# A change to a kernel

A Trainium2 kernel in Tile. Each change is traced through the code before it is run; then its result is given, and at the end why.

## The inputs

From the reference program:

~~~python
D_MODEL = 1024
BATCH = 1
SEQ = 256
DEPTH = 2
CHUNK = 64
Q_BLOCK = 128
SSD_HEADS = 8
SSD_HEAD_DIM = 64
SSD_WIDTH = SSD_HEADS * SSD_HEAD_DIM
SSD_GROUPS = 2
SSD_STATE = 128
SSD_CONV = 4
SSD_CHUNK = CHUNK
DIFF_HEADS = 4
DIFF_HEAD_DIM = 64
DIFF_V_DIM = 2 * DIFF_HEAD_DIM
DIFF_WIDTH = DIFF_HEADS * DIFF_V_DIM
ROT_DIM = DIFF_HEAD_DIM // 4
ROPE_THETA = 500000.0
MIX_WIDTH = SSD_WIDTH + DIFF_WIDTH
CONV_CH = SSD_WIDTH + 2 * SSD_GROUPS * SSD_STATE
QK_WIDTH = DIFF_HEADS * 2 * DIFF_HEAD_DIM
IN_SPLITS = (SSD_WIDTH, SSD_WIDTH + CONV_CH, SSD_WIDTH + CONV_CH + SSD_HEADS,
             SSD_WIDTH + CONV_CH + SSD_HEADS + QK_WIDTH,
             SSD_WIDTH + CONV_CH + SSD_HEADS + 2 * QK_WIDTH)
IN_COLS = SSD_WIDTH + CONV_CH + SSD_HEADS + 2 * QK_WIDTH + DIFF_WIDTH
D_FF = 2816
FFN_RES_WEIGHT = 0.5
DEEPNORM_ALPHA = (2 * DEPTH) ** 0.25
DEEPNORM_BETA = (8 * DEPTH) ** -0.25
N_SUB = 3
LN_EPS = 1e-5
~~~

The reference program's inputs, by name, type and shape:

~~~text
x: float32 [1, 256, 1024]
c: float32 [1, 1024]
positions: int32 [1, 256]
w_ada: float32 [2, 1024, 9216]
b_ada: float32 [2, 9216]
w_ffn_in: float32 [2, 2, 1024, 5632]
w_ffn_out: float32 [2, 2, 2816, 1024]
w_in: float32 [2, 1024, 3080]
conv_w: float32 [2, 4, 1024]
conv_b: float32 [2, 1024]
dt_bias: float32 [2, 8]
a_log: float32 [2, 8]
d_skip: float32 [2, 8]
ssd_norm_w: float32 [2, 512]
diff_lambda: float32 [2, 4, 64]
subln_w: float32 [2, 128]
w_out: float32 [2, 1024, 1024]
ln_g: float32 [2, 3, 1024]
ln_b: float32 [2, 3, 1024]
~~~

## The kernel

This version passes the check below. Parts that the changes do not touch are left out, as marked.

~~~python
import math
from contextlib import ExitStack
import numpy as np
import concourse.bass as bass
import concourse.tile as tile
from concourse import mybir
from concourse.masks import make_identity
from concourse._compat import with_exitstack
F32 = mybir.dt.float32
F32R = mybir.dt.float32r
I32 = mybir.dt.int32
AF = mybir.ActivationFunctionType
ALU = mybir.AluOpType
AX = mybir.AxisListType
PSUM = bass.MemoryType.PSUM
P = 128
D = 1024
KT = D // P
SEQ = 256
T = SEQ // P
DEPTH = 2
DFF = 2816
BC = 256
NB = DFF // BC
N_SUB = 3
ALPHA = (2 * DEPTH) ** 0.25
EPS = 1e-5
HEADS = 8
HD = 64
CHUNK = 64
ROPE_THETA = 500000.0
# ... lines 32 to 39 stand in the diff
    ctx: ExitStack,
    tc: tile.TileContext,
    x_in: bass.AP,
    c_in: bass.AP,
    positions: bass.AP,
    w_ada: bass.AP,
    b_ada: bass.AP,
    w_ffn_in: bass.AP,
# ... lines 48 to 61 left out
):
    nc = tc.nc
    V, S, G, PE = nc.vector, nc.scalar, nc.gpsimd, nc.tensor
    cp = ctx.enter_context(tc.tile_pool(name="cp", bufs=1))
    wp = ctx.enter_context(tc.tile_pool(name="wp", bufs=NW))
    rp = ctx.enter_context(tc.tile_pool(name="rp", bufs=NRAW))
    hp = ctx.enter_context(tc.tile_pool(name="hp", bufs=NDEF + LAG))
    tp = ctx.enter_context(tc.tile_pool(name="tp", bufs=2))
    sm = ctx.enter_context(tc.tile_pool(name="sm", bufs=3))
    pacc = ctx.enter_context(tc.tile_pool(name="pacc", bufs=2, space=PSUM))
    pgu = ctx.enter_context(tc.tile_pool(name="pgu", bufs=2, space=PSUM))
    pms = ctx.enter_context(tc.tile_pool(name="pms", bufs=2, space=PSUM))
    def wtile(shape, name, dt=F32):
        return wp.tile([P] + list(shape), dt, tag="w", name=name)
    def mps(name):
        return pms.tile([P, 512], F32, tag="ms", name=name)
    def gps(name):
        return pgu.tile([P, 512], F32, tag="gu", name=name)
    def aps(name):
        return pacc.tile([P, D], F32, tag="acc", name=name)
    def f(ap):
        return ap.bitcast(F32)
    def mm3(o, lh, ll, rh, rl, first, last):
        PE.matmul(o, lhsT=lh, rhs=rh, start=first, stop=False)
        PE.matmul(o, lhsT=lh, rhs=rl, start=False, stop=False)
        PE.matmul(o, lhsT=ll, rhs=rh, start=False, stop=last)
    def split(src, hi, lo):
        S.copy(hi, src)
        V.tensor_tensor(lo, src, f(hi), op=ALU.subtract)
    ident = cp.tile([P, P], F32, name="ident")
    make_identity(nc, ident)
    ones = cp.tile([P, P], F32, name="ones")
    G.memset(ones, 1.0)
    tri = cp.tile([P, P], F32, name="tri")
    G.affine_select(out=tri, in_=ones, compare_op=ALU.is_ge, fill=0.0, base=0,
                    pattern=[[1, P]], channel_multiplier=-1)
    gtm = cp.tile([P, P], F32, name="gtm")
    G.affine_select(out=gtm, in_=ones, compare_op=ALU.is_gt, fill=0.0, base=0,
                    pattern=[[-1, P]], channel_multiplier=1)
    neghalf = cp.tile([P, 16], F32, name="neghalf")
    G.memset(neghalf, -0.5)
    xs = cp.tile([P, T, D], F32, name="xs")
    uH = cp.tile([P, T, KT, P], F32R, name="uH")
    uL = cp.tile([P, T, KT, P], F32R, name="uL")
    def rstd(ms, n, name):
        r = sm.tile([P, 16], F32, tag="rs", name=name)
        G.tensor_tensor(r[:, :n], ms, neghalf[:, :n], op=ALU.pow)
        return r
    items = []
    pos = {"load": 0, "hi": 0, "lo": 0}
    raws, tiles, done = {}, {}, {}
    late = []
    def plan(kind, key, src):
        done[kind, key] = 2 * len(items) + 2
        items.append((kind, key, src))
    def issue_loads(upto):
        while pos["load"] < min(upto, len(items)):
            kind, key, src = items[pos["load"]]
            shape = [P, KT, BC] if kind == "cols" else [P, 2, D]
            raw = rp.tile(shape, F32, tag="raw", name=f"raw_{key}")
# ... lines 122 to 127 stand in the diff
        return raws[i][:, 4 * h:4 * h + 4, :] if kind == "cols" else raws[i][:, h, :]
    def hi_step():
# ... lines 130 to 136 stand in the diff
        hi = wtile(shape, f"h{key}_{h}", F32R)
        lo = wtile(shape, f"l{key}_{h}", F32R)
        tiles.setdefault((kind, key), []).append((hi, lo))
        S.copy(hi, raw_half(n))
        pos["hi"] += 1
        return True
    def hi(n):
        for _ in range(n):
            if pos["hi"] >= 2 * len(items) or pos["hi"] >= 2 * pos["load"] or not hi_step():
                return
    def step(n=1):
        for _ in range(n):
            k = pos["lo"]
            if k >= 2 * len(items):
                return
# ... lines 152 to 160 stand in the diff
                ht, lt = tiles[kind, key][h]
                V.tensor_tensor(lt, raw_half(k), f(ht), op=ALU.subtract)
            pos["lo"] += 1
            if h == 1:
                issue_loads(i + 1 + NRAW)
    def upto(kind, key):
        step(done[kind, key] - pos["lo"])
    def take(kind, key):
        upto(kind, key)
        return tiles.pop((kind, key))
    def flush():
        while late:
            late.pop(0)()
    cT = cp.tile([P, KT], F32, name="cT")
    bcol = []
    def setup_cond():
        crow = tp.tile([KT, P], F32, tag="row8", name="crow", bufs=1)
        nc.sync.dma_start(crow, c_in.rearrange("o (k p) -> (o k) p", p=P))
        brs = []
        for l in range(DEPTH):
            br = tp.tile([72, P], F32, tag=f"brow{l}", name=f"br{l}", bufs=1)
            brs.append(br)
            nc.sync.dma_start(br, b_ada[l].rearrange("(r p) -> r p", p=P))
        for t in range(T):
            nc.sync.dma_start(xs[:, t, :], x_in[0, t * P:(t + 1) * P, :])
        issue_loads(NRAW)
        pc = mps("pc")
        PE.transpose(pc[:, :KT], crow, ident[:KT, :KT])
        S.activation(cT, pc[:, :KT], AF.Silu)
        for l in range(DEPTH):
            pb = mps(f"pb{l}")
            PE.transpose(pb[:, :72], brs[l], ident[:72, :72])
            bt = cp.tile([P, 72], F32, name=f"bcol{l}")
# ... lines 194 to 201 stand in the diff
        return [(l, 3 * s + 2, q) for q in range(4)]
    def ada_step(key, raw, k):
        l, ch, q = key
        kt = 2 * q + k
        s, w = divmod(ch, 3)
        if kt == 0:
            adas[l, ch] = wtile([D], f"ada{l}_{ch}")
            if w == 2:
                G.memset(adas[l, ch], 0.0)
                nc.sync.dma_start(adas[l, ch][0:1, :], b_ada[l, ch * D:(ch + 1) * D].unsqueeze(0))
        acc = adas[l, ch]
        if kt == 0 and w < 2:
            V.tensor_scalar(acc, raw, cT[:, 0:1], None, op0=ALU.mult)
        else:
# ... lines 216 to 221 stand in the diff
            gr = wtile([D], f"gate{l}_{s}")
            gates[l, s] = gr
            half = 1.0 if s == 1 else 0.5
            for h in range(2):
                pp = mps(f"pg{l}_{s}_{h}")
# ... lines 227 to 320 stand in the diff
                fn()
        return gap
    H1 = lambda: hi(1)
    H2 = lambda: hi(2)
    ST = lambda: step(1)
    def form_a(o, t, w):
        for kt in range(KT):
            wh, wl = w[kt // 4]
            mm3(o, uH[:, t, kt, :], uL[:, t, kt, :], wh[:, kt % 4, :], wl[:, kt % 4, :], kt == 0, kt == KT - 1)
    def form_b(o, w, j):
        sl = slice(j * P, (j + 1) * P)
        for kt in range(KT):
            wh, wl = w[kt // 4]
            mm3(o, wh[:, kt % 4, sl], wl[:, kt % 4, sl], uH[:, :, kt, :], uL[:, :, kt, :], kt == 0, kt == KT - 1)
    class Ffn:
        def __init__(self, l, s, ada):
# ... lines 337 to 341 left out
            self.ada = list(ada)
        def plan_in(self, b):
            plan("cols", f"g{self.nm}_{b}", self.win[:, b * BC:(b + 1) * BC])
            plan("cols", f"u{self.nm}_{b}", self.win[:, DFF + b * BC:DFF + (b + 1) * BC])
        def plan_out(self, b):
            plan("rows", f"o{self.nm}_{b}", self.wout[b * BC:(b + 1) * BC, :])
        def plan(self):
            for b in range(NA):
                self.plan_in(b)
        def plan_rest(self):
            n = NB - NA - 1
            for b in range(NA, NB):
                self.plan_in(b)
                if b == NA:
                    for k in range(NA):
                        self.plan_out(k)
                else:
                    self.plan_out(b - 1)
                i = b - NA
                m = len(self.ada)
                lo_, hi_ = m * min(i, n) // n, m * min(i + 1, n) // n
                for a in self.ada[lo_:hi_]:
                    plan_ada(*a)
                self.mark = getattr(self, "mark", {})
                self.mark[b] = 2 * len(items)
            self.plan_out(NB - 1)
        def weights(self, b):
            return take("cols", f"g{self.nm}_{b}"), take("cols", f"u{self.nm}_{b}")
# ... lines 370 to 372 left out
        def evac(self, o, name):
            sg = tp.tile([P, BC], F32, tag="sg", name="sg" + name)
            S.activation(sg, o[:, 0:BC], AF.Silu)
# ... lines 376 to 378 left out
        def mm_a(self, t, b):
            if b not in self.wa:
                self.wa[b] = self.weights(b)
            o = gps(f"oa{self.nm}_{t}{b}")
# ... lines 383 to 385 left out
        def evac_a(self, t, b):
            self.oa[t, b] = self.evac(self.oa[t, b], f"a{self.nm}_{t}{b}")
        def turn_a(self, t, b):
            hf = self.oa.pop((t, b))
# ... lines 390 to 392 left out
            pt = mps(f"ph{self.nm}_{t}{b}")
            for j in range(2):
                PE.transpose(pt[:, j * P:(j + 1) * P], hf[:, j * P:(j + 1) * P], ident)
            ptv = pt[:, 0:BC].rearrange("p (j c) -> p j c", j=2)
            split(ptv, hH[:, :, t * P:(t + 1) * P], hL[:, :, t * P:(t + 1) * P])
        def start(self):
            for b in range(NA):
# ... lines 400 to 406 stand in the diff
                self.wos[b] = take("rows", f"o{self.nm}_{b}")
# ... lines 408 to 414 stand in the diff
        def out_both(self, b, j):
            self.out_mm(0, b, j)
            if b < NB - NDEF:
                self.out_mm(1, b, j)
        def rest(self, nxt):
            w0 = self.mark[NA]
            seq = [(1, b) for b in range(NA)]
            ev = [(0, b) for b in range(1, NA)] + seq
            prev = (0, 0)
            for i, (t, b) in enumerate(seq):
                self.mm_a(t, b)
                self.turn_a(*prev)
                self.evac_a(*ev[i])
                prev = ev[i]
                step((w0 - pos["lo"]) * (i + 1) // (len(seq) + 1))
                flush()
            for e in ev[len(seq):]:
                self.turn_a(*prev)
                self.evac_a(*e)
# ... lines 434 to 436 left out
            upto("rows", f"o{self.nm}_{0}")
# ... lines 438 to 440 left out
            rows = None
            for b in range(NA, NB):
                step(self.mark[b] - pos["lo"])
                w = self.weights(b)
                self.htile(b)
                if b == NB - 1:
                    rows = ln_rows(self.l, self.s)
                    target = done["rows", f"o{self.nm}_{b}"] + (4 if nxt else 0)
                else:
                    target = self.mark[b + 1]
                for j in range(2):
                    step((target - pos["lo"] + 1 - j) // (2 - j))
                    o = gps(f"ob{self.nm}_{b}{j}")
                    form_b(o[:, 0:BC], w[0], j)
                    form_b(o[:, BC:2 * BC], w[1], j)
                    self.out_both(b - 1, j)
                    hf = self.evac(o, f"b{self.nm}_{b}{j}")
# ... lines 458 to 468 stand in the diff
                return
            finish(self.l, self.s, 0, self.accs[0], rows, gaps({0: [H2], 1: [H1], 2: [ST], 3: [ST], 4: [ST], 5: [ST]}))
            nxt.start()
            finish(self.l, self.s, 1, self.accs[1], rows, gaps(nxt.gap1()))
    inv2pi = 1.0 / (2.0 * math.pi)
    cs_t = cp.tile([P, T, 2, 8], F32, name="cs_t")
    lam_t = cp.tile([P, DEPTH], F32, name="lam_t")
    nega = cp.tile([P, DEPTH * HEADS], F32, name="nega")
    dtb = cp.tile([P, DEPTH * HEADS], F32, name="dtb")
    dsk = cp.tile([P, DEPTH * HEADS], F32, name="dsk")
    def setup_mixer():
        inv = np.float32(ROPE_THETA) ** (-np.arange(8, dtype=np.float32) * np.float32(2.0) / np.float32(16))
        posi = sm.tile([P, T], I32, tag="posi", name="posi", bufs=1)
        for t in range(T):
            nc.sync.dma_start(posi[:, t:t + 1], positions[0:1, t * P:(t + 1) * P].rearrange("o p -> p o"))
        posf = sm.tile([P, T], F32, tag="posf", name="posf", bufs=1)
        V.tensor_copy(posf, posi)
        ang = sm.tile([P, T, 8], F32, tag="ang", name="ang", bufs=1)
        for j in range(8):
            V.tensor_scalar(ang[:, :, j], posf, float(inv[j]), None, op0=ALU.mult)
        MAGIC = 12582912.0
        kk = sm.tile([P, T, 8], F32, tag="kk", name="kk", bufs=1)
        V.tensor_scalar(kk, ang, inv2pi, None, op0=ALU.mult)
        V.tensor_scalar(kk, kk, MAGIC, None, op0=ALU.add)
        V.tensor_scalar(kk, kk, MAGIC, None, op0=ALU.subtract)
        c1 = 6.28125
        c2 = float(np.float32(np.float32((2 * math.pi - c1) * 2 ** 20).astype(np.int32)) / 2 ** 20)
        c3 = 2 * math.pi - c1 - c2
        for cc in (c1, c2, c3):
            V.scalar_tensor_tensor(ang, kk, -cc, ang, op0=ALU.mult, op1=ALU.add)
        V.tensor_scalar(ang, ang, 3.1415925, -3.1415925, op0=ALU.min, op1=ALU.max)
        S.activation(cs_t[:, :, 1, :], ang, AF.Sin)
        sh = sm.tile([P, T, 8], F32, tag="sh", name="sh", bufs=1)
        S.activation(sh, ang, AF.Sin, scale=0.5)
        V.tensor_tensor(sh, sh, sh, op=ALU.mult)
        V.tensor_scalar(cs_t[:, :, 0, :], sh, -2.0, 1.0, op0=ALU.mult, op1=ALU.add)
        nc.sync.dma_start(nega, a_log.rearrange("l h -> (l h)").partition_broadcast(P))
        nc.sync.dma_start(dtb, dt_bias.rearrange("l h -> (l h)").partition_broadcast(P))
        nc.sync.dma_start(dsk, d_skip.rearrange("l h -> (l h)").partition_broadcast(P))
        lt = wtile([DEPTH * 2, 2, 64], "dl")
        nc.sync.dma_start(lt.rearrange("p a b d -> p (a b d)"),
                          diff_lambda.rearrange("l r d -> (l r d)").partition_broadcast(P))
        S.activation(nega, nega, AF.Exp)
        V.tensor_scalar(nega, nega, -1.0, None, op0=ALU.mult)
        V.tensor_scalar(dsk, dsk, 0.5, None, op0=ALU.mult)
        V.tensor_tensor(lt[:, :, 0, :], lt[:, :, 0, :], lt[:, :, 1, :], op=ALU.mult)
        le = sm.tile([P, DEPTH * 2], F32, tag="le", name="le", bufs=1)
        V.tensor_reduce(le, lt[:, :, 0, :], axis=AX.X, op=ALU.add)
        S.activation(le, le, AF.Exp)
        for l in range(DEPTH):
            li = 0.8 - 0.6 * math.exp(-0.3 * l)
            V.tensor_tensor(lam_t[:, l:l + 1], le[:, 2 * l + 1:2 * l + 2], le[:, 2 * l:2 * l + 1], op=ALU.subtract)
# ... lines 521 to 527 stand in the diff
            self.qk = None
        def plan_cols(self, key, c0):
            plan("cols", key + self.nm, self.win[:, c0:c0 + BC])
        def plan(self):
# ... lines 532 to 543 stand in the diff
                plan("rows", f"w{q}{self.nm}", self.wo2d[q * 256:(q + 1) * 256, :])
        def proj(self, i, t):
            o = gps(f"oqk{self.nm}_{t}{i}")
            for j in range(2):
                k = 2 * i + j
                if k not in self.w:
                    self.w[k] = take("cols", f"qk{k}{self.nm}")
                form_a(o[:, j * BC:(j + 1) * BC], t, self.w[k])
            self.o[i, t] = o
        def evac(self, i, t):
            S.copy(self.qk[i][:, t, :], self.o.pop((i, t)))
        def start(self):
            self.qk = [wtile([T, 512], f"qk{self.nm}_{i}") for i in range(2)]
            for i in range(2):
                self.proj(i, 0)
        def gap1(self):
            return {1: [H1], 2: [lambda: self.evac(0, 0)], 3: [ST], 4: [ST]}
        def rest(self, nxt):
            mixer(self, nxt)
    def mixer(mx_, nxt):
        l, qk, nm = mx_.l, mx_.qk, mx_.nm
# ... lines 565 to 567 left out
        cvr = tp.tile([40, P], F32, tag="cvr", name="cvr" + nm, bufs=1)
        nc.sync.dma_start(cvr[0:32, :], conv_w[l].rearrange("i (c p) -> (i c) p", p=P))
        nc.sync.dma_start(cvr[32:40, :], conv_b[l].rearrange("(c p) -> c p", p=P))
        wdt = sm.tile([P, KT, HEADS], F32, tag="wdt", name="wdt" + nm, bufs=1)
        nc.sync.dma_start(wdt, win[:, DT0:DT0 + HEADS].rearrange("(k p) c -> p k c", p=P))
        snw = tp.tile([P, 512], F32, tag="snw", name="snw" + nm, bufs=1)
        nc.sync.dma_start(snw, ssd_norm_w[l].partition_broadcast(P))
        sbw = tp.tile([P, P], F32, tag="sbw", name="sbw" + nm, bufs=1)
        nc.sync.dma_start(sbw, subln_w[l].partition_broadcast(P))
        qkT = [wtile([4, SEQ], f"qkT{nm}_{i}") for i in range(2)]
        qT, kT = qkT
        def rope(i, t):
            qv = qk[i][:, t, :].rearrange("p (m d) -> p m d", m=8)
            tr = sm.tile([P, 4, 8, 8], F32, tag="rope", name=f"rope{nm}_{i}{t}", bufs=1)
            co = cs_t[:, t, 0, :].unsqueeze(1).broadcast_to([P, 8, 8])
            si = cs_t[:, t, 1, :].unsqueeze(1).broadcast_to([P, 8, 8])
# ... lines 584 to 589 left out
            V.tensor_tensor(t2, tr[:, 2], tr[:, 3], op=ALU.add)
        def turn_qk(i, t):
            pt = mps(f"pqk{nm}_{i}{t}")
            for p_ in range(4):
                PE.transpose(pt[:, p_ * P:(p_ + 1) * P], qk[i][:, t, p_ * P:(p_ + 1) * P], ident)
            S.copy(qkT[i][:, :, t * P:(t + 1) * P], pt.rearrange("p (a b) -> p a b", a=4))
        xcx = wtile([4, SEQ], "xcx" + nm)
        xcb = wtile([4, SEQ], "xcb" + nm)
        cv = sm.tile([P, 5, 8], F32, tag="cv", name="cv" + nm, bufs=1)
        xo = {}
        def xbc_mm(b):
            w = take("cols", f"c{b}{nm}")
            o = gps(f"oc{nm}_{b}")
# ... lines 603 to 627 left out
        def sx(name):
            return sm.tile(bcs, F32, tag="sx", name=name + nm, bufs=6)
# ... lines 630 to 673 left out
        at = {}
        def scores_mm(t):
            nk = (t + 1) * P
            if t == 0:
                sc = aps(f"sc{nm}_0").rearrange("p (j h k) -> p j h k", j=2, h=4)
                scv = [sc[:, 0], sc[:, 1]]
            else:
                scv = [aps(f"sc{nm}_1{j}").rearrange("p (h k) -> p h k", h=4) for j in range(2)]
            at[t] = scv
            for j in range(2):
                for h in range(4):
                    PE.matmul(scv[j][:, h, :], lhsT=qT[64 * j:64 * j + 64, h, t * P:(t + 1) * P],
                              rhs=kT[64 * j:64 * j + 64, h, 0:nk], start=True, stop=True)
        def softmax(t):
            nk = (t + 1) * P
            scv = at[t]
            pr = [wtile([4, nk], f"pr{nm}_{t}{j}") for j in range(2)]
            mx = sm.tile([P, 8], F32, tag="mx", name=f"mx{nm}_{t}", bufs=2)
            ssum = sm.tile([P, 8], F32, tag="ss", name=f"ss{nm}_{t}", bufs=2)
            for j in range(2):
                V.memset(scv[j][0:CHUNK, :, nk - CHUNK:nk], -1e30)
                V.tensor_reduce(mx[:, 4 * j:4 * j + 4], scv[j], axis=AX.X, op=ALU.max)
                V.tensor_scalar(mx[:, 4 * j:4 * j + 4], mx[:, 4 * j:4 * j + 4], -0.125, None, op0=ALU.mult)
                for h in range(4):
                    S.activation(pr[j][:, h, :], scv[j][:, h, :], AF.Exp, bias=mx[:, 4 * j + h:4 * j + h + 1],
                                 scale=0.125, accum_out=ssum[:, 4 * j + h:4 * j + h + 1])
            at[t] = pr, ssum
# ... lines 701 to 709 left out
        def turn_a(t):
            aT = wtile([T, 4, P], f"aT{nm}_{t}")
            for kt in range(t + 1):
                pt = mps(f"paT{nm}_{t}{kt}")
# ... lines 714 to 717 left out
        def av(t, vt):
# ... lines 719 to 724 left out
            sq = wtile([512], f"sqo{nm}_{t}")
# ... lines 726 to 745 left out
        def gram():
            g_ = wtile([2, 3, P], "gm" + nm)
            for g in range(2):
                Bt, Ct = xcb[:, g, :], xcb[:, 2 + g, :]
                pg = mps(f"pgm{nm}_{g}")
# ... lines 751 to 758 left out
        def turn_x(t):
            pt = mps(f"pxs{nm}_{t}")
# ... lines 761 to 770 left out
        def seg(t):
            am = ssd[t]
            mt = wtile([HEADS, P], f"mt{nm}_{t}")
            for g in range(2):
# ... lines 775 to 777 left out
                S.activation(mt[:, 4 * g:4 * g + 4, :], ps.rearrange("p (h k) -> p h k", h=4), AF.Exp)
            ssd[t] = mt
        def seg_mul(t):
            mt = ssd[t]
            for g in range(2):
                mg = mt[:, 4 * g:4 * g + 4, :]
                V.tensor_tensor(mg, mg, gm[:, g, t, :].unsqueeze(1).broadcast_to([P, 4, P]), op=ALU.mult)
        def carry():
            xe = wtile([512], "xe" + nm)
            V.tensor_tensor(h3(xe), h3(xd[:, 0, :]), hbc(ecs[:, 0:8]), op=ALU.mult)
            pf = mps("pf" + nm)
            for g in range(2):
                PE.matmul(pf[:, g * 256:(g + 1) * 256], lhsT=gm[:, g, 2, :], rhs=xe[:, g * 256:(g + 1) * 256],
                          start=True, stop=True)
            yo = wtile([512], "yo" + nm)
            V.tensor_tensor(h3(yo), h3(pf), hbc(ecs[:, 8:16]), op=ALU.mult)
            V.tensor_tensor(xk[:, 1, :], xk[:, 1, :], yo, op=ALU.add)
        yvt = []
        def y_mm(t):
            mt = ssd.pop(t)
            pd = mps(f"pd{nm}_{t}")
            for h in range(HEADS):
                PE.matmul(pd[:, h * HD:(h + 1) * HD], lhsT=mt[:, h, :], rhs=xd[:, t, h * HD:(h + 1) * HD],
                          start=True, stop=True)
            if not yvt:
                yvt.append(wtile([T, 512], "yv" + nm))
            V.tensor_tensor(yvt[0][:, t, :], pd, xk[:, t, :], op=ALU.add)
        def gate_z(t):
            o = zv.pop(("z", t))
            yv = yvt[0][:, t, :]
            zt = wtile([512], f"zt{nm}_{t}")
            S.activation(zt, o, AF.Tanh, scale=0.5)
            V.scalar_tensor_tensor(zt, zt, 1.0, o, op0=ALU.add, op1=ALU.mult)
            V.tensor_tensor(yv, yv, zt, op=ALU.mult)
            sy = sm.tile([P, 2], F32, tag="sy", name=f"sy{nm}_{t}")
            for g in range(2):
                gs = slice(g * 256, (g + 1) * 256)
                S.activation(zt[:, gs], yv[:, gs], AF.Square, accum_out=sy[:, g:g + 1])
            V.tensor_scalar(sy, sy, 0.25 / 256.0, EPS, op0=ALU.mult, op1=ALU.add)
            r = rstd(sy, 2, f"ry{nm}_{t}")
            y = yc(t, 0)
            for g in range(2):
                gs = slice(g * 256, (g + 1) * 256)
                V.scalar_tensor_tensor(y[:, gs], yv[:, gs], r[:, g:g + 1], snw[:, gs], op0=ALU.mult, op1=ALU.mult)
        def to_feature(t, half):
            y = yc(t, half)
            pt = mps(f"py{nm}_{t}{half}")
            for k in range(4):
                PE.transpose(pt[:, k * P:(k + 1) * P], y[:, k * P:(k + 1) * P], ident)
            split(pt.rearrange("p (k c) -> p k c", k=4), uH[:, t, 4 * half:4 * half + 4, :],
                  uL[:, t, 4 * half:4 * half + 4, :])
        wo = {}
        accs = {}
        def proj(t, half):
            if t not in accs:
                accs[t] = aps(f"acc{nm}_{t}")
            for k in range(4 * half, 4 * half + 4):
                if k // 2 not in wo:
                    wo[k // 2] = take("rows", f"w{k // 2}{nm}")
                wh, wl = wo[k // 2][k % 2]
                for h in range(2):
# ... lines 839 to 844 stand in the diff
        V.tensor_copy(cv.rearrange("p a b -> p (a b)"), pcv[:, :40])
        V.tensor_scalar(snw, snw, 0.5, None, op0=ALU.mult)
        V.tensor_scalar(sbw, sbw, 1.0 - lam_init, None, op0=ALU.mult)
        split(wdt, wdh, wdl)
# ... lines 849 to 862 stand in the diff
        xbc_mm(2)
# ... lines 864 to 887 stand in the diff
        tok_mm("v", 0)
        vt = wtile([T, 512], "vt" + nm)
        seg_pre(1)
        seg_mul(0)
        combine(1)
# ... lines 893 to 916 stand in the diff
        gate_z(1)
        proj(0, 1)
        to_feature(0, 0)
        rows = ln_rows(l, s)
        proj(0, 0)
        to_feature(1, 0)
        proj(1, 1)
        proj(1, 0)
        step(4)
# ... lines 926 to 957 stand in the diff
def kernel(**inputs):
    import numpy as _np
    import concourse.bacc as _bacc
    import concourse.tile as _tile
    from concourse import mybir as _mybir
    from concourse.bass_utils import run_bass_kernel_spmd as _run
    nc = _bacc.Bacc("TRN2", target_bir_lowering=False, num_devices=1)
    arrays, args = {}, []
    for name in _INS:
        a = _np.ascontiguousarray(inputs[name])
        arrays[f"in_{name}_dram"] = a
        args.append(nc.dram_tensor(f"in_{name}_dram", a.shape, _mybir.dt.from_np(a.dtype), kind="ExternalInput").ap())
    for i, (shape, dtype) in enumerate(_OUTS):
        dt = _mybir.dt.from_np(_np.dtype(dtype))
        args.append(nc.dram_tensor(f"out_{i}_dram", shape, dt, kind="ExternalOutput").ap())
# ... lines 973 to 977 left out
~~~

## The check

Each version is built for the chip and then run in the instruction-level simulator with its race detector on. The run must end, and the outputs must be finite and agree with the reference within bounds. A version can fail by a data race, a semaphore race, a deadlock, NaN or inf, wrong values, a read of memory that it has not written, or a refusal by the build. The simulator fills memory that was never written with NaN and refuses most reads of bytes that still belong to an earlier tile. Tile gives a tile its slot at its first write; tiles of one tag take their slots in the order in which the code first writes them, while other ready work may be reordered; a deadlock over slots is found when the kernel is built.

## Change 1, to the kernel above

~~~diff
--- before.py
+++ after.py
@@ -32,8 +32,8 @@
 Z0, X0, DT0, Q0, K0, V0 = 0, 512, 1536, 1544, 2056, 2568
 NA = 2
 NDEF = 3
-NW = 31
-NRAW = 3
+NW = 26
+NRAW = 4
 LAG = 1
 @with_exitstack
 def kernel_body(
@@ -122,6 +122,13 @@
             nc.sync.dma_start(raw, src.rearrange("(k p) c -> p k c", p=P))
             raws[pos["load"]] = raw
             pos["load"] += 1
+    sel = []
+    for h in range(2):
+        sl = cp.tile([P, P], F32, name=f"sel{h}")
+        G.memset(sl, 0.0)
+        G.memset(sl[32 * h:32 * h + 2, :], 1.0)
+        G.memset(sl[64 + 32 * h:65 + 32 * h, :], 1.0)
+        sel.append(sl)
     def raw_half(n):
         i, h = divmod(n, 2)
         kind = items[i][0]
@@ -130,7 +137,7 @@
         n = pos["hi"]
         i, h = divmod(n, 2)
         kind, key, _ = items[i]
-        if kind == "ada":
+        if kind in ("ada", "adp"):
             return False
         issue_loads(i + 1)
         shape = [4, BC] if kind == "cols" else [D]
@@ -152,9 +159,9 @@
             i, h = divmod(k, 2)
             kind, key, _ = items[i]
             issue_loads(i + 1)
-            if kind == "ada":
+            if kind in ("ada", "adp"):
                 pos["hi"] = max(pos["hi"], k + 1)
-                ada_step(key, raw_half(k), h)
+                (ada_step if kind == "ada" else adp_step)(key, raw_half(k), h)
             else:
                 if pos["hi"] <= k:
                     hi_step()
@@ -194,8 +201,8 @@
             V.tensor_copy(bt, pb[:, :72])
             bcol.append(bt)
     mods, gates, adas = {}, {}, {}
-    def plan_ada(l, ch, q):
-        plan("ada", (l, ch, q), w_ada[l, q * 256:(q + 1) * 256, ch * D:(ch + 1) * D])
+    def plan_ada(l, ch, q, pe=False):
+        plan("adp" if pe else "ada", (l, ch, q), w_ada[l, q * 256:(q + 1) * 256, ch * D:(ch + 1) * D])
     def plan_mod(l, s):
         return [(l, 3 * s + w, q) for w in range(2) for q in range(4)]
     def plan_gate(l, s):
@@ -216,6 +223,59 @@
             V.scalar_tensor_tensor(acc, raw, cT[:, kt:kt + 1], acc, op0=ALU.mult, op1=ALU.add)
         if kt == KT - 1:
             late.append(lambda: ada_post(l, s, w, adas.pop((l, ch))))
+    adp = {"free": None}
+    def adp_step(key, raw, k):
+        l, ch, q = key
+        kt = 2 * q + k
+        s, w = divmod(ch, 3)
+        if kt == 0:
+            if (l, s) == (0, 0):
+                adp[l, ch] = gps(f"adp{l}_{ch}")
+            elif adp["free"] is None:
+                two = aps(f"adp{l}_{ch}")
+                adp[l, ch], adp["free"] = two[:, 0:512], two[:, 512:1024]
+            else:
+                adp[l, ch], adp["free"] = adp["free"], None
+            V.memset(adp[l, ch], 0.0)
+        pa = adp[l, ch]
+        for h in range(2):
+            j = 32 * (2 * k + h)
+            PE.matmul(pa[j:j + 1, :], lhsT=cT[:, kt:kt + 1], rhs=raw[:, h * 512:(h + 1) * 512],
+                      start=(q == 0), stop=(q == 3), tile_position=(0, j))
+        if kt == KT - 1:
+            late.append(lambda: adp_post(l, s, w, adp.pop((l, ch))))
+    def adp_post(l, s, w, pa):
+        ch = 3 * s + w
+        cpy = wtile([512], f"adc{l}_{ch}")
+        S.copy(cpy, pa)
+        if w == 2:
+            adp["free"] = None
+            gr = wtile([D], f"gate{l}_{s}")
+            gates[l, s] = gr
+            half = 1.0 if s == 1 else 0.5
+            for h in range(2):
+                c0 = ch * D + h * 512
+                nc.sync.dma_start(cpy[32 * h + 1:32 * h + 2, :], b_ada[l, c0:c0 + 512].unsqueeze(0))
+            for h in range(2):
+                pp = mps(f"pg{l}_{s}_{h}")
+                PE.matmul(pp, lhsT=sel[h], rhs=cpy, start=True, stop=True)
+                V.tensor_scalar(gr[:, h * 512:(h + 1) * 512], pp, 1.0, half, op0=ALU.add, op1=ALU.mult)
+            return
+        pp = mps(f"pm{l}_{ch}")
+        for k in range(KT):
+            PE.matmul(pp[:, k:k + 1], lhsT=cpy[:, (k % 4) * P:(k % 4 + 1) * P], rhs=sel[k // 4][:, 0:1],
+                      start=True, stop=True)
+        mod_cols(l, s, w, pp)
+    def mod_cols(l, s, w, pp):
+        ch = 3 * s + w
+        if w == 0:
+            mods[l, s] = sm.tile([P, 2, KT], F32, tag="mod", name=f"mod{l}_{s}", bufs=3)
+        md = mods[l, s]
+        bc = bcol[l][:, ch * KT:(ch + 1) * KT]
+        if w == 0:
+            V.tensor_tensor(md[:, 0, :], pp[:, :KT], bc, op=ALU.add)
+        else:
+            V.scalar_tensor_tensor(md[:, 1, :], pp[:, :KT], 1.0, bc, op0=ALU.add, op1=ALU.add)
     def ada_post(l, s, w, acc):
         ch = 3 * s + w
         if w == 2:
@@ -227,94 +287,109 @@
                 PE.matmul(pp, lhsT=ones, rhs=acc[:, h * 512:(h + 1) * 512], start=True, stop=True)
                 V.tensor_scalar(gr[:, h * 512:(h + 1) * 512], pp, 1.0, half, op0=ALU.add, op1=ALU.mult)
             return
-        if w == 0:
-            mods[l, s] = sm.tile([P, 2, KT], F32, tag="mod", name=f"mod{l}_{s}", bufs=3)
-        md = mods[l, s]
         pp = mps(f"pm{l}_{ch}")
         for k in range(KT):
             PE.matmul(pp[:, k:k + 1], lhsT=acc[:, k * P:(k + 1) * P], rhs=ones[:, 0:1], start=True, stop=True)
-        bc = bcol[l][:, ch * KT:(ch + 1) * KT]
-        if w == 0:
-            V.tensor_tensor(md[:, 0, :], pp[:, :KT], bc, op=ALU.add)
-        else:
-            V.scalar_tensor_tensor(md[:, 1, :], pp[:, :KT], 1.0, bc, op0=ALU.add, op1=ALU.add)
+        mod_cols(l, s, w, pp)
+    HALF = (slice(0, 512), slice(512, 1024))
+    def add2(a2, name):
+        nm_ = sm.tile([P, 1], F32, tag="nm", name="nm" + name)
+        V.tensor_scalar(nm_, a2[:, 0:1], a2[:, 1:2], -1.0 / D, op0=ALU.add, op1=ALU.mult)
+        return nm_
+    def sum_sq(src, nmean, junk, name):
+        ss = sm.tile([P, 2], F32, tag="css", name="ss" + name)
+        for h in range(2):
+            S.activation(junk[:, HALF[h]], src[:, HALF[h]], AF.Square, bias=nmean, accum_out=ss[:, h:h + 1])
+        return ss
     def rstd_of(ss, name):
-        ve = sm.tile([P, 1], F32, tag="ve", name="ve" + name)
-        V.tensor_scalar(ve, ss, 1.0 / D, EPS, op0=ALU.mult, op1=ALU.add)
-        return rstd(ve, 1, "r" + name)
-    def neg_mean(sm_, name):
-        nm_ = sm.tile([P, 1], F32, tag="nm", name="nm" + name)
-        V.tensor_scalar(nm_, sm_, -1.0 / D, None, op0=ALU.mult)
-        return nm_
-    def centred_sq(src, nmean, junk, name):
-        ss = sm.tile([P, 1], F32, tag="css", name="ss" + name)
-        S.activation(junk, src, AF.Square, bias=nmean, accum_out=ss)
-        return ss
-    def modulate(l, s, t, nmean, junk, gap):
-        md = mods[l, s]
+        ve = sm.tile([P, 2], F32, tag="ve", name="ve" + name)
+        V.tensor_scalar(ve[:, 0:1], ss[:, 0:1], ss[:, 1:2], 1.0 / D, op0=ALU.add, op1=ALU.mult)
+        V.tensor_scalar(ve[:, 1:2], ve[:, 0:1], EPS, None, op0=ALU.add)
+        return rstd(ve[:, 1:2], 1, "r" + name)
+    def standardise(l, s, t, nmean, ss, gap, turn):
         nm = f"m{l}_{s}_{t}"
-        ss = centred_sq(xs[:, t, :], nmean, junk, nm)
-        gap(2)
         r = rstd_of(ss, nm)
         gap(3)
         xn = wtile([D], "xn" + nm)
         pts = []
         for h in range(2):
-            hs = slice(512 * h, 512 * (h + 1))
-            V.tensor_scalar(xn[:, hs], xs[:, t, hs], nmean[:, 0:1], r[:, 0:1], op0=ALU.add, op1=ALU.mult)
-            pt = mps(f"pt{nm}_{h}")
+            V.tensor_scalar(xn[:, HALF[h]], xs[:, t, HALF[h]], nmean[:, 0:1], r[:, 0:1], op0=ALU.add, op1=ALU.mult)
+            pt = turn(h)
             pts.append(pt)
             for k in range(4):
                 kk = 4 * h + k
                 PE.transpose(pt[:, k * P:(k + 1) * P], xn[:, kk * P:(kk + 1) * P], ident)
         gap(4)
+        return pts
+    def modulate(l, s, t, pts, gap):
+        md = mods[l, s]
+        nm = f"m{l}_{s}_{t}"
         for h in range(2):
             u = tp.tile([P, 4, P], F32, tag="u", name=f"u{nm}_{h}")
             for k in range(4):
                 kk = 4 * h + k
-                S.activation(u[:, k, :], pts[h][:, k * P:(k + 1) * P], AF.Identity,
-                             bias=md[:, 0, kk:kk + 1], scale=md[:, 1, kk:kk + 1])
+                src = pts[h][:, k * P:(k + 1) * P]
+                if k < 2:
+                    S.activation(u[:, k, :], src, AF.Identity, bias=md[:, 0, kk:kk + 1], scale=md[:, 1, kk:kk + 1])
+                else:
+                    V.tensor_scalar(u[:, k, :], src, md[:, 1, kk:kk + 1], md[:, 0, kk:kk + 1],
+                                    op0=ALU.mult, op1=ALU.add)
             split(u, uH[:, t, 4 * h:4 * h + 4, :], uL[:, t, 4 * h:4 * h + 4, :])
             gap(5 + h)
-    def modulate_first(t, gap):
+    def first_stats(t):
         nm = f"i{t}"
-        s1 = sm.tile([P, 1], F32, tag="s1", name="s1" + nm)
-        V.tensor_reduce(s1, xs[:, t, :], axis=AX.X, op=ALU.add)
-        nmean = neg_mean(s1, nm)
-        modulate(0, 0, t, nmean, aps("jk" + nm), gap)
+        s1 = sm.tile([P, 2], F32, tag="s1", name="s1" + nm)
+        for h in range(2):
+            V.tensor_reduce(s1[:, h:h + 1], xs[:, t, HALF[h]], axis=AX.X, op=ALU.add)
+        nmean = add2(s1, nm)
+        two = aps("pt" + nm)
+        ss = sum_sq(xs[:, t, :], nmean, two, nm)
+        return standardise(0, 0, t, nmean, ss, gaps({}), lambda h: two[:, HALF[h]])
     def ln_rows(l, s):
         lg = wtile([D], f"lg{l}_{s}")
         nc.sync.dma_start(lg, ln_g[l, s].partition_broadcast(P))
         lb = wtile([D], f"lb{l}_{s}")
         nc.sync.dma_start(lb, ln_b[l, s].partition_broadcast(P))
-        return lg, lb
+        slb = sm.tile([P, 1], F32, tag="slb", name=f"slb{l}_{s}", bufs=2)
+        S.activation(lb, lb, AF.Identity, accum_out=slb)
+        return lg, lb, slb
     def next_sub(l, s):
         if s < N_SUB - 1:
             return l, s + 1
         return (l + 1, 0) if l < DEPTH - 1 else None
     def finish(l, s, t, acc, rows, gap):
-        lg, lb = rows
+        lg, lb, slb = rows
         nm = f"p{l}_{s}_{t}"
         fg = wtile([D], "fg" + nm)
         gap(0)
-        V.tensor_tensor(fg, acc, gates[l, s], op=ALU.mult)
-        s1 = sm.tile([P, 1], F32, tag="s1", name="s1" + nm)
-        V.scalar_tensor_tensor(fg, xs[:, t, :], ALPHA, fg, op0=ALU.mult, op1=ALU.add, accum_out=s1)
-        nmean = neg_mean(s1, nm)
-        ss = centred_sq(fg, nmean, acc, nm)
-        V.scalar_tensor_tensor(fg, fg, nmean[:, 0:1], lg, op0=ALU.add, op1=ALU.mult)
+        s1 = sm.tile([P, 2], F32, tag="s1", name="s1" + nm)
+        for h in range(2):
+            hs = HALF[h]
+            V.tensor_tensor(fg[:, hs], acc[:, hs], gates[l, s][:, hs], op=ALU.mult)
+            V.scalar_tensor_tensor(fg[:, hs], xs[:, t, hs], ALPHA, fg[:, hs], op0=ALU.mult, op1=ALU.add,
+                                   accum_out=s1[:, h:h + 1])
+        nmean = add2(s1, nm)
+        ss = sum_sq(fg, nmean, acc, nm)
+        sq = sm.tile([P, 1], F32, tag="sq1", name="sq" + nm)
+        V.scalar_tensor_tensor(fg, fg, nmean[:, 0:1], lg, op0=ALU.add, op1=ALU.mult, accum_out=sq)
         r = rstd_of(ss, nm)
         gap(1)
         nx = next_sub(l, s)
         if nx is None:
-            for h in range(2):
-                hs = slice(512 * h, 512 * (h + 1))
+            for hs in HALF:
                 V.scalar_tensor_tensor(xs[:, t, hs], fg[:, hs], r[:, 0:1], lb[:, hs], op0=ALU.mult, op1=ALU.add)
                 nc.sync.dma_start(out[0, t * P:(t + 1) * P, hs], xs[:, t, hs])
             return
-        s2 = sm.tile([P, 1], F32, tag="s2", name="s2" + nm)
-        V.scalar_tensor_tensor(xs[:, t, :], fg, r[:, 0:1], lb, op0=ALU.mult, op1=ALU.add, accum_out=s2)
-        modulate(nx[0], nx[1], t, neg_mean(s2, "q" + nm), acc, gap)
+        n2 = sm.tile([P, 2], F32, tag="n2", name="n2" + nm)
+        V.tensor_scalar(n2[:, 0:1], sq, r[:, 0:1], slb[:, 0:1], op0=ALU.mult, op1=ALU.add)
+        V.tensor_scalar(n2[:, 1:2], n2[:, 0:1], -1.0 / D, None, op0=ALU.mult)
+        for hs in HALF:
+            V.scalar_tensor_tensor(xs[:, t, hs], fg[:, hs], r[:, 0:1], lb[:, hs], op0=ALU.mult, op1=ALU.add)
+        nmean = n2[:, 1:2]
+        ss = sum_sq(xs[:, t, :], nmean, acc, "q" + nm)
+        gap(2)
+        pts = standardise(nx[0], nx[1], t, nmean, ss, gap, lambda h: mps(f"pt{nm}_{h}"))
+        modulate(nx[0], nx[1], t, pts, gap)
     def gaps(table):
         def gap(i):
             for fn in table.get(i, ()):
@@ -400,7 +475,7 @@
                 self.mm_a(0, b)
         def gap1(self):
             return {1: [H1], 2: [lambda: self.evac_a(0, 0)], 3: [ST], 4: [ST]}
-        def out_mm(self, t, b, j):
+        def out_mm(self, t, b, j, halves=(0, 1)):
             if self.accs[t] is None:
                 self.accs[t] = aps(f"acc{self.nm}_{t}")
             if b not in self.wos:
@@ -408,7 +483,7 @@
             hH, hL = self.hts[b]
             wh, wl = self.wos[b][j]
             tk = slice(t * P, (t + 1) * P)
-            for h in range(2):
+            for h in halves:
                 cs = slice(h * 512, (h + 1) * 512)
                 mm3(self.accs[t][:, cs], hH[:, j, tk], hL[:, j, tk], wh[:, cs], wl[:, cs],
                     b == 0 and j == 0, b == NB - 1 and j == 1)
@@ -458,11 +533,13 @@
                     hH, hL = self.hts[b]
                     split(hf, hH[:, j, :], hL[:, j, :])
                     flush()
-            for j in range(2):
-                self.out_mm(0, NB - 1, j)
-            for b in range(NB - NDEF, NB):
+            for h in range(2):
                 for j in range(2):
-                    self.out_mm(1, b, j)
+                    self.out_mm(0, NB - 1, j, (h,))
+            for h in range(2):
+                for b in range(NB - NDEF, NB):
+                    for j in range(2):
+                        self.out_mm(1, b, j, (h,))
             if nxt is None:
                 for t in range(T):
                     finish(self.l, self.s, t, self.accs[t], rows, gaps({}))
@@ -521,7 +598,7 @@
             V.tensor_scalar(lam_t[:, l:l + 1], lam_t[:, l:l + 1], li, None, op0=ALU.subtract)
     class Mixer:
         def __init__(self, l, ada):
-            self.l, self.ada = l, list(ada)
+            self.l, self.ada = l, ada
             self.win, self.wo2d = w_in[l], w_out[l]
             self.nm = f"x{l}"
             self.w, self.o = {}, {}
@@ -532,12 +609,15 @@
             for i, c0 in enumerate((Q0, Q0 + BC, K0, K0 + BC)):
                 self.plan_cols(f"qk{i}", c0)
         def plan_rest(self):
-            for b in (2, 3, 0, 1):
+            early, ada = self.ada
+            for n, b in enumerate((2, 3, 0, 1)):
                 self.plan_cols(f"c{b}", X0 + b * BC)
+                for a in early[2 * n:2 * n + 2]:
+                    plan_ada(*a, pe=True)
             for i in range(2):
                 self.plan_cols(f"v{i}", V0 + i * BC)
-            for a in self.ada:
-                plan_ada(*a)
+            for a in ada:
+                plan_ada(*a, pe=True)
             for i in range(2):
                 self.plan_cols(f"z{i}", Z0 + i * BC)
             for q in (2, 3, 0, 1):
@@ -839,6 +919,8 @@
                     cs = slice(h * 512, (h + 1) * 512)
                     mm3(accs[t][:, cs], uH[:, t, k, :], uL[:, t, k, :], wh[:, cs], wl[:, cs],
                         half == 1 and k == 4, half == 0 and k == 3)
+        def cols(n):
+            upto("cols", n + nm)
         mx_.proj(0, 1)
         pcv = mps("pcv" + nm)
         PE.transpose(pcv[:, :40], cvr, ident[:40, :40])
@@ -849,14 +931,14 @@
         rope(0, 0)
         mx_.evac(1, 0)
         turn_qk(0, 0)
-        step(2)
+        cols("c2")
         rope(1, 0)
         mx_.proj(1, 1)
         mx_.w = {}
         turn_qk(1, 0)
         mx_.evac(0, 1)
         rope(0, 1)
-        step(2)
+        cols("c3")
         dtp = dt_mm()
         mx_.evac(1, 1)
         rope(1, 1)
@@ -864,24 +946,25 @@
         turn_qk(0, 1)
         turn_qk(1, 1)
         dt_finish(*dtp)
-        step(2)
+        cols("c0")
         xbc_evac(2)
         scores_mm(0)
         xbc_mm(3)
         softmax(0)
-        step(2)
+        cols("c1")
         xbc_evac(3)
-        scores_mm(1)
         xbc_mm(0)
         cums()
-        softmax(1)
-        step(2)
+        cols("v0")
+        flush()
         xbc_evac(0)
+        scores_mm(1)
         gm = gram()
         xbc_mm(1)
+        softmax(1)
         seg_pre(0)
         combine(0)
-        step(2)
+        cols("v1")
         xbc_evac(1)
         turn_a(0)
         seg(0)
@@ -893,24 +976,23 @@
         S.copy(vt[:, 0, :], zv.pop(("v", 0)))
         turn_x(0)
         turn_x(1)
-        step(2)
         seg(1)
         y_mm(0)
         tok_mm("v", 1)
+        cols("z0")
         seg_mul(1)
         turn_a(1)
         S.copy(vt[:, 1, :], zv.pop(("v", 1)))
         av(0, vt)
         carry()
-        step(2)
+        cols("z1")
         y_mm(1)
-        upto("cols", f"z0{nm}")
         tok_mm("z", 0)
         flush()
         av(1, vt)
         gate_z(0)
         to_feature(0, 1)
-        step(2)
+        upto("rows", f"w2{nm}")
         tok_mm("z", 1)
         to_feature(1, 1)
         upto("rows", f"w3{nm}")
@@ -926,32 +1008,29 @@
         finish(l, s, 0, accs[0], rows, gaps({0: [H2], 1: [H1], 2: [ST], 3: [ST], 4: [ST], 5: [ST]}))
         nxt.start()
         finish(l, s, 1, accs[1], rows, gaps(nxt.gap1()))
-    if True:
-        subs = []
-        for l in range(DEPTH):
-            m = [plan_mod(l, s) for s in range(N_SUB)]
-            g = [plan_gate(l, s) for s in range(N_SUB)]
-            if l + 1 < DEPTH:
-                after = plan_mod(l + 1, 0) + plan_gate(l + 1, 0)
-            else:
-                after = []
-            first = m[1] + g[0] + m[2] if l == 0 else m[1] + m[2]
-            subs += [Ffn(l, 0, first), Mixer(l, g[1]), Ffn(l, 2, g[2] + after)]
-        for a in plan_mod(0, 0):
-            plan_ada(*a)
-        n0 = 2 * len(items)
-        for sub in subs:
-            sub.plan()
-            sub.plan_rest()
-        setup_cond()
-        step(n0)
-        flush()
-        setup_mixer()
-        modulate_first(0, gaps({3: [H1]}))
-        subs[0].start()
-        modulate_first(1, gaps(subs[0].gap1()))
-        for i, sub in enumerate(subs):
-            sub.rest(subs[i + 1] if i + 1 < len(subs) else None)
+    subs = []
+    for l in range(DEPTH):
+        m = [plan_mod(l, s) for s in range(N_SUB)]
+        g = [plan_gate(l, s) for s in range(N_SUB)]
+        after = plan_mod(l + 1, 0) if l + 1 < DEPTH else []
+        subs += [Ffn(l, 0, m[1] + g[0]), Mixer(l, (m[2], g[1])), Ffn(l, 2, g[2] + after)]
+    for a in plan_mod(0, 0):
+        plan_ada(*a, pe=True)
+    n0 = 2 * len(items)
+    for sub in subs:
+        sub.plan()
+        sub.plan_rest()
+    setup_cond()
+    pts = [first_stats(t) for t in range(T)]
+    step(n0)
+    flush()
+    setup_mixer()
+    hi(2)
+    modulate(0, 0, 0, pts[0], gaps({}))
+    subs[0].start()
+    modulate(0, 0, 1, pts[1], gaps({5: [lambda: subs[0].evac_a(0, 0)]}))
+    for i, sub in enumerate(subs):
+        sub.rest(subs[i + 1] if i + 1 < len(subs) else None)
 _INS = ['x', 'c', 'positions', 'w_ada', 'b_ada', 'w_ffn_in', 'w_ffn_out', 'w_in', 'conv_w', 'conv_b',
         'dt_bias', 'a_log', 'd_skip', 'ssd_norm_w', 'diff_lambda', 'subln_w', 'w_out', 'ln_g', 'ln_b']
 _OUTS = [((1, 256, 1024), 'float32')]
~~~

### Trace

1. Hunks in diff order.
- NW goes 31 to 26 (tag "w"); NRAW goes 3 to 4 (tag "raw").
- `sel0`, `sel1` are new constants in `cp`.
- Items gain the kind "adp", with a flag in `plan_ada`.
- `adp_step`, `adp_post` and `mod_cols` are new, using tags "gu", "acc", "w", "ms" and "mod".
- LayerNorm statistics are taken per half; `modulate` is split; `slb`, `n2` and `sq1` are new in `sm`.
- `out_mm` takes `halves`, and the closing loops are reordered.
- `Mixer.plan_rest` interleaves conditioning items; `step(2)` becomes `cols(...)`; `scores_mm(1)` and `softmax(1)` move later.
- The startup order changes.

2. Space. A "w" slot is 4 KiB, so 5 fewer save 20 KiB. One more raw slot (8×256×4) costs 8 KiB and `sel` costs 1 KiB. The total shrinks. PSUM pools are unchanged: 4 + 2 + 2 banks.

3. Row layout in `adp_step`. `j = 32 * (2 * k + h)`: k=0 gives rows 0 and 32; k=1 gives 64 and 96. First trip, q=0: all four rows start. Middle trip, q=1, kt=2 and 3: rows accumulate. Last, q=3: they stop. Does the `start` of row 32 wipe the bits of row 0 in the same bank? The Trainium skill's PSUM page says the clear covers the bank only on the quadrants the matmul writes, and M=1 writes one quadrant. The four groups are independent.

4. Unwritten rows. `S.copy(cpy, pa)` reads 128 partitions while matmuls write four. `V.memset(adp[l, ch], 0.0)` wrote all of them, and a matmul with one output row touches no other data. No NaN reaches `cpy`.

5. Operand legality. The stationary operand is `cT[:, kt:kt+1]` (128×1), the moving one F32 with 512 columns, one bank out. Output starts 0/32/64/96 match `tile_position=(0, j)`, as the TensorE page requires of column tiles, and different column tiles may share a bank. How the builder sizes the tile when only the position is given is not printed; some doubt stays.

6. Summation. `sel[h]` has ones at rows 32h, 32h+1 and 64+32h. Rows 32h and 64+32h are the k=0 and k=1 partial sums of half h. Row 32h+1 is zero for shifts and scales, and the bias for gates, written by the DMA to `cpy[32 * h + 1:32 * h + 2, :]` after the copy. `adp_post` with `sel[k // 4][:, 0:1]` and column block `k % 4` gives modulation column k. The values agree with the old `ones` product.

7. "acc" slots (two).
- Startup: `first_stats` takes both, and both `modulate` calls precede the first `out_mm`. The startup `adp` tiles use both "gu" slots, copied in `flush()` before `subs[0].start()`.
- Mixer items: qk0–3, c2, ch6 q0–1, c3, ch6 q2–3, c0, ch7 q0–1, c1, ch7 q2–3, v0, v1, ch5 q0–3, z0, z1. `cols("c3")` takes one slot for channel 6; channel 7 uses its second half through `adp["free"]`. `scores_mm(0)` takes the other.
- `cols("v0")` ends channel 7 and `flush()` copies both, so `scores_mm(1)` finds one slot freed there and the other freed by `softmax(0)`. That explains the move. Channel 5 then takes one at `cols("z0")`, after `softmax(1)`, and is copied in the `flush()` after `tok_mm("z", 0)`, ahead of the first printed `proj`. `adp["free"] = None` drops the unused half, so layer 1 starts clean.

8. Can a look-ahead `ST` run an adp item while both accumulators belong to an Ffn? Position is done(o10)+4 before `finish`; four ST entries (gaps 2–5) reach done+8, the end of qk3; `gap1` adds two, the end of c2. The next item is the first adp, reached only in `cols("c3")`. `hi_step` returns False for "adp". No early allocation occurs.

9. Does NW=26 deadlock?
- Last Ffn block, b=10: w 8, out weights of 8 and 9 8, rows 2, gate 1 = 19; steps add 12, giving 31. That exceeds 26. Is it a cycle? The `form_b` calls that free w read only w and `uH`, not the blocked tiles, so that ready work runs and eight slots come back.
- What cannot free before `fg`: t=1 of that `finish` holds qk weights 16, lg, lb and gate 3, `fg` 1 = 20. At `xn`, `fg` and rows are dead: 16, c2 high and low 2, one qk tile, `xn` = 20.
- Mixer start: 16 + c2 4 + qk 2 + qkT 2 = 24, and `proj(0,1)` frees eight of those independently.
- Output part: wo 16, rows 2, gate 1, plus feature tiles; some tiles lie in omitted lines, but the visible sum stays near 24, and next-sub weights from `step(4)` block nothing that frees wo.
No cycle is visible; the margin is thin.

10. Raw tiles: on finishing item i, `issue_loads(i + 1 + NRAW)` loads through i+4; item i is just consumed, so in code order only the raw tiles of items i+1 to i+4 are still to be read. Four slots suffice.

11. Coverage. Each layer: mods 1 and gate 0 in Ffn 0; mods 2 and gate 1 in the mixer; gate 2 and the next layer's mods 0 in Ffn 2. mods(0,0) come at startup, flushed before `modulate`. mods(l,2) are flushed at "v0", gate(l,1) later, both before the mixer's `finish`. "mod" has three slots and two or fewer are live.

12. Mean shortcut. The new xs is c·r + lb, with c = (fg − mean)·lg and `sq` its sum; `sq*r + slb` is therefore its row sum, and n2 scales it by −1/D. `slb` is written by the Identity activation with `accum_out`, `lb` rewritten in place unchanged. In `rstd_of`, (ss0+ss1)/D + EPS is correct. Pointer scalars share F32.

13. Bank sharing. In `modulate`, ScalarE and VectorE read one bank for k<2 and k≥2; Tile serialises same-bank pairs of engines. `first_stats` uses `two` as junk for squares, then transposes over it: a tracked write after write. Two "ms" tiles stay held across gap(4), whose `ST` uses no "ms" tile and no flush.

14. `out_mm` by halves: each half is its own bank; start is only at b==0, j==0; the last trip b=10, j=1 still closes each half. The `cols`, `upto` and `take` keys match the planned names ("c2"+nm, "w2"+nm).

15. Weighing. No fault was found. The riskiest new access is the four column-tile groups in one bank, closed by the per-quadrant clear and `V.memset(adp[l, ch], 0.0)`. Next come slots at NW=26 and unseen "ms" holders across the earlier `flush()`; a failure there would be a build-time deadlock. The forecast is a pass.

Verdict before the run: it passes the check (chance of passing: 76 in 100).

### Result

The version passed the check.

## Why change 1 passed

A near version deadlocked:

~~~text
DeadlockException: Deadlock detected!
Tile accx0_1_3822 (needed by I-3823, InstMatmult from kernel.py::85) is waiting for a slot of tag 'acc' of pool 'pacc' (bufs=2); all of that tag's slots are held by accx0_0_3733, adp0_5_3444.
[cut]
~~~

From that version to this one:

~~~diff
--- before.py
+++ after.py
@@ -250,4 +250,5 @@
         S.copy(cpy, pa)
         if w == 2:
+            adp["free"] = None
             gr = wtile([D], f"gate{l}_{s}")
             gates[l, s] = gr
~~~

The tightest place is tag `acc`, with two slots. The gate of channel 5 takes a whole `aps` tile but uses only the half `two[:, 0:512]`; the other half is parked in `adp["free"]`. In `adp_post`, under `if w == 2:`, the line `adp["free"] = None` drops it, so after `S.copy(cpy, pa)` nothing reads or writes that tile and its slot returns before both mixer accumulators are needed.

The near version lacks only that line. There the parked half survives until the first "adp" item of layer 1, channel 6, which takes the `else` branch and writes it with `V.memset(adp[l, ch], 0.0)`. Tile `adp0_5` therefore stays live until layer 1. Its message says this: `accx0_1` waits for a slot while `accx0_0` and `adp0_5` hold both. The layer 1 access comes in the code after the whole layer 0 mixer, which needs `accx0_1`; the message shows that the wait closes on itself.

The deciding rule comes from the code and the message: a tile keeps its slot until its last access, and a half handed on later counts as one. Channels 6 and 7 are safe because channel 7 consumes the second half and sets `free` to `None` itself.

The trace in hindsight. The forecast was right. Step 7 decided it: it names `adp["free"] = None`, the freed half and layer 1, though it gives the line as keeping layer 1 clean and does not spell out the layer 0 wait for `accx0_1`. Step 1's "`step(2)` becomes `cols(...)`" is incomplete: of nine `step(2)` lines removed, seven become `cols`, one becomes `upto("rows", f"w2{nm}")` and one goes without a substitute. The other counts hold, among them 31 and 24 in step 9. Step 9's "read only w and `uH`" leaves out `uL`, which `form_b` also reads; it is not a blocked tile, so the argument stands. Step 9's "stays near 24" rested on left-out lines, and step 5 left open how the builder sizes a tile from the position alone. The pass shows that neither these nor the unseen "ms" holders fail in the build and the simulator, though it does not confirm the sum near 24; the chip was not run.

To carry over. When a change parks the unused half of a pooled tile for later reuse, find the next use on every path and check that the tile's slot is not needed before it.
